# A change to a kernel

A Trainium2 kernel in raw Bass. Each change is traced through the code before it is run; then its result is given, and at the end why.

## The inputs

From the reference program:

~~~python
D_MODEL = 1024
BATCH = 1
SEQ = 512
DEPTH = 1
HEAD_DIM = 64
Q_BLOCK = 128
NSA_Q_HEADS = 8
NSA_KV_GROUPS = 2
NSA_HPG = NSA_Q_HEADS // NSA_KV_GROUPS
CMP_BLOCK = 32
CMP_STRIDE = 16
CMP_HIDDEN = 4 * HEAD_DIM
SLC_BLOCK = 64
N_SELECT = 16
N_LOCAL_FORCED = 2
WIN = 512
DIL_PATTERNS = ((128, 1), (512, 4), (2048, 16))
DIL_HPG = 4
DIL_HEADS = DIL_HPG * len(DIL_PATTERNS)
REL_BUCKETS = 32
REL_MAX_DIST = 2048
N_HEADS_TOTAL = NSA_Q_HEADS + DIL_HEADS
D_FF = 2816
EPS = 1e-6
NEG = -1e30
BIG = 1e30
NSA_Q_W = NSA_Q_HEADS * HEAD_DIM
NSA_KV_W = NSA_KV_GROUPS * HEAD_DIM
DIL_W = DIL_HEADS * HEAD_DIM
PROJ_WIDTHS = (NSA_Q_W, NSA_KV_W, NSA_KV_W, NSA_KV_W, NSA_KV_W, NSA_KV_W, NSA_KV_W,
               3 * NSA_Q_HEADS, DIL_W, DIL_W, DIL_W, D_MODEL, D_MODEL)
PROJ_WIDTH = sum(PROJ_WIDTHS)
BRANCH_A_W = NSA_Q_W
BRANCH_B_W = DIL_HPG * HEAD_DIM
kernel_name = "hybrid_nsa_dilated_macaron_block"
_drawn_inputs = setup_inputs
def setup_inputs(seed: int = 0) -> dict:
    key = jax.random.key(seed)
    ks = jax.random.split(key, 24)
    def w(k, shape, fan_in):
        return jax.random.normal(k, shape, jnp.float32) * fan_in ** -0.5
    def gain(k):
        return 1.0 + 0.05 * jax.random.normal(k, (DEPTH, D_MODEL), jnp.float32)
    L = DEPTH
    return {
        "x": jax.random.normal(ks[0], (BATCH, SEQ, D_MODEL), jnp.float32),
        "ffn1_norm_pre": gain(ks[1]),
        "ffn1_w_gu": w(ks[2], (L, D_MODEL, 2 * D_FF), D_MODEL),
        "ffn1_w_down": w(ks[3], (L, D_FF, D_MODEL), D_FF),
        "ffn1_norm_post": gain(ks[4]),
        "mix_norm_pre": gain(ks[5]),
        "w_in": w(ks[6], (L, D_MODEL, PROJ_WIDTH), D_MODEL),
        "cmp_pos_k": 0.1 * jax.random.normal(ks[7], (L, CMP_BLOCK, HEAD_DIM), jnp.float32),
        "cmp_w1_k": w(ks[8], (L, CMP_BLOCK * HEAD_DIM, CMP_HIDDEN), CMP_BLOCK * HEAD_DIM),
        "cmp_w2_k": w(ks[9], (L, CMP_HIDDEN, HEAD_DIM), CMP_HIDDEN),
        "cmp_pos_v": 0.1 * jax.random.normal(ks[10], (L, CMP_BLOCK, HEAD_DIM), jnp.float32),
        "cmp_w1_v": w(ks[11], (L, CMP_BLOCK * HEAD_DIM, CMP_HIDDEN), CMP_BLOCK * HEAD_DIM),
        "cmp_w2_v": w(ks[12], (L, CMP_HIDDEN, HEAD_DIM), CMP_HIDDEN),
        "w_branch_nsa": w(ks[13], (L, BRANCH_A_W, D_MODEL), BRANCH_A_W),
        "w_branch_dil": w(ks[14], (L, BRANCH_B_W, D_MODEL), BRANCH_B_W),
        "w_out": w(ks[15], (L, D_MODEL, D_MODEL), D_MODEL),
        "mix_norm_post": gain(ks[16]),
        "ffn2_norm_pre": gain(ks[17]),
        "ffn2_w_gu": w(ks[18], (L, D_MODEL, 2 * D_FF), D_MODEL),
        "ffn2_w_down": w(ks[19], (L, D_FF, D_MODEL), D_FF),
        "ffn2_norm_post": gain(ks[20]),
        "rel_bias": 0.1 * jax.random.normal(ks[21], (REL_BUCKETS, N_HEADS_TOTAL), jnp.float32),
    }
def setup_inputs(seed=0):
    import zlib
    import numpy as np
    out = dict(_drawn_inputs(seed))
    spreads = {}
    factors = {'cmp_pos_k': 5.941, 'ffn2_norm_post': 3.745}
    for name, (base, spread) in spreads.items():
        noise = np.random.default_rng([zlib.crc32(name.encode()), seed]).standard_normal(out[name].shape)
        drawn = base * np.exp(spread * noise) if base else spread * noise
        out[name] = __import__('jax').numpy.asarray(drawn.astype(out[name].dtype))
    for name, factor in factors.items():
        out[name] = (out[name] * factor).astype(out[name].dtype)
    return out
~~~

## The kernel

This version passes the check below. Parts that the changes do not touch are left out, as marked.

~~~python
import math
import concourse.bass as bass
import numpy as np
from concourse import mybir
F32 = mybir.dt.float32
F32R = mybir.dt.float32r
ALU = mybir.AluOpType
ACT = mybir.ActivationFunctionType
AX_X = mybir.AxisListType.X
P = 128
S, D, F = 512, 1024, 2816
NT = S // P
KD = D // P
KF = F // P
HD = 64
NSA_H, NSA_G, HPG = 8, 2, 4
DIL_H, SLOTS = 12, 4
CB, CS = 32, 16
NCMP = (S - CB) // CS + 1
CPAD = 32
BUCKETS, MAX_DIST = 32, 2048
EPS = 1e-6
SCALE = HD ** -0.5
MASKED = 1e30
BIGGEST = 3e38
QN = 0
KCMP, VCMP, KSLC, VSLC, KWIN, VWIN = (NSA_H * HD + i * NSA_G * HD for i in range(6))
GN = NSA_H * HD + 6 * NSA_G * HD
QD = GN + 3 * NSA_H
KDL = QD + DIL_H * HD
VDL = KDL + DIL_H * HD
GA = VDL + DIL_H * HD
GB = GA + D
DIL_KEYS = 2 * P
NSA_W = 640
CMP_W = 1024
D0_W = 384
D12_W = 256
NSA_AT, CMP_AT = 0, NSA_W
# ... lines 40 to 42 left out
TAB_W = D2_AT + D12_W
assert TAB_W == 5 * S
BIAS_PARTS = ((0, 1), (2, 3, 4))
BIAS_BANKS = (4, 5, 6, 4, 5)
CMP_ZERO = CB - 1 + CS * (CPAD - 1)
W = 2048
UP, DOWN = KF, KF // 2
FFN1 = 0
PROJ = FFN1 + UP + DOWN
NPROJ, NV, NCOMP = 10, 4, 4
MIX = PROJ + NPROJ
GATE = MIX + NV + NCOMP
NGATE = 8
BDIL = GATE + NGATE
BNSA = BDIL + 1
OUT = BNSA + 2
FFN2 = OUT + 4
STEPS = FFN2 + UP + DOWN
PAIR_PROJ = UP
PAIR_GATE = PAIR_PROJ + NV
PAIR_FFN2 = PAIR_GATE + NGATE
def bucket(d):
    d = np.maximum(d, 0)
    exact = BUCKETS // 2
    large = exact + (np.log(np.maximum(d, exact).astype(np.float32) / np.float32(exact))
                     / np.float32(math.log(MAX_DIST / exact)) * (BUCKETS - exact)).astype(np.int32)
    return np.where(d < exact, d, np.minimum(large, BUCKETS - 1))
# ... lines 70 to 103 left out
def place(row):
    kind, _, t, _ = row
    return (t // 2 * 2 if t % 2 else 4 + t // 2) + (kind == "w") * (1 if t % 2 else 2)
def layer_kernel(nc, x, g1_pre, w1_gu, w1_down, g1_post, gm_pre, w_in, pos_k, cw1_k, cw2_k,
                 pos_v, cw1_v, cw2_v, w_bn, w_bd, w_out, gm_post, g2_pre, w2_gu, w2_down, g2_post,
                 rel, onehot, out):
    DIL, CMP, NSA = units()
    NDU, NNU = len(DIL), len(NSA)
    N0 = NDU + NT
    K = 1024
    ARENA = 207 * K
    base = (nc.sbuf_base + 31) // 32 * 32
    nc.alloc_sbuf_tensor("arena", [P, ARENA], mybir.dt.uint8)
    def at(name, offset, shape, dt=F32):
        return nc.alloc_sbuf_tensor_at(name, [P] + shape, dt, offset=base + offset)
# ... lines 119 to 124 left out
    R = 96 * K
    Y = R + 88 * K
    SM = Y + 16 * K
# ... lines 128 to 146 left out
    v_all = at("v_all", R + 40 * K, [NT, D])
# ... lines 148 to 161 left out
    vb_lo = at("vb_lo", R + 76 * K, [16, 64], F32R)
    blk = at("blk", R + 80 * K, [16, 64])
    kb_hi = at("kb_hi", R + 84 * K, [16, 64], F32R)
    kb_lo = at("kb_lo", R + 88 * K, [16, 64], F32R)
    pair_k = at("pair_k", R + 92 * K, [NSA_G, S])
    pair_v = at("pair_v", R + 96 * K, [NSA_G, S])
    hid_row = at("hid_row", R + 80 * K, [2, 2, P])
    gates_row = at("gates_row", R + 96 * K, [S])
    vc_diag = at("vc_diag", R + 100 * K + 128, [NSA_G, HPG * HD])
    gates = at("gates", R + 102 * K + 128, [NT, NSA_H, 3])
    f_nsa = at("f_nsa", R + 102 * K + 512, [2, 8])
    f_c = at("f_c", R + 102 * K + 640, [NT, 8])
    nm_c = at("nm_c", R + 102 * K + 768, [2, 8])
# ... lines 175 to 189 left out
    o = [SM]
    def small(name, shape, dt=F32):
        t = at(name, o[0], shape, dt)
        o[0] += (4 * int(np.prod(shape)) + 31) // 32 * 32
        assert o[0] <= ARENA
        return t
    sq = small("sq", [S])
    acc = small("acc", [S])
    rb = at("rb", SM, [S])
# ... lines 199 to 201 left out
    ones = small("ones", [P])
# ... lines 203 to 205 left out
    rstd = small("rstd", [NT])
# ... lines 207 to 209 left out
    stat_d = small("stat_d", [16])
    c_p = small("c_p", [4, 2, SLOTS])
    c_n = small("c_n", [NT, 2, SLOTS])
    valid = small("valid", [1])
    warm = small("warm", [1])
    x_ss = small("x_ss", [NT])
    rstd_s = small("rstd_s", [4])
    kc_pad = small("kc_pad", [2 * NSA_G, CPAD])
    ps = nc.alloc_psum_tensor("ps", [P, 8, S], F32)
    vec_dram = nc.dram_tensor("bias_by_distance", [20, TAB_W], F32, kind="Internal").ap()
    rep_n = nc.dram_tensor("bias_rows_sparse", [P, NSA_H, NSA_W], F32, kind="Internal").ap()
    rep_d0 = nc.dram_tensor("bias_rows_dense", [P, SLOTS, D0_W], F32, kind="Internal").ap()
    rep_d1 = nc.dram_tensor("bias_rows_strided4", [P, SLOTS, D12_W], F32, kind="Internal").ap()
    rep_d2 = nc.dram_tensor("bias_rows_strided16", [P, SLOTS, D12_W], F32, kind="Internal").ap()
    rep_c = nc.dram_tensor("bias_rows_compressed", [CPAD, NSA_H, CMP_W], F32, kind="Internal").ap()
    st_dram = nc.dram_tensor("dilated_stats", [S, 16], F32, kind="Internal").ap()
    c_dram = nc.dram_tensor("dilated_weights", [S, 8], F32, kind="Internal").ap()
    sem = lambda name: nc.alloc_semaphore(name)
    raw_loaded = [sem("raw_loaded0"), sem("raw_loaded1")]
    hi_half, g1_loaded = sem("hi_half"), sem("g1_loaded")
    xfT_done, xf_copied, y_copied, o_ready = sem("xfT_done"), sem("xf_copied"), sem("y_copied"), sem("o_ready")
    g_scaled, up_scaled, x_summed = sem("g_scaled"), sem("up_scaled"), sem("x_summed")
# ... lines 232 to 236 left out
    xT_done = sem("xT_done")
    act_read, dve_read = sem("act_read"), sem("dve_read")
    h_ready, hhi_ready, hlo_ready = sem("h_ready"), sem("hhi_ready"), sem("hlo_ready")
    y_done, y_squared, y_summed = sem("y_done"), sem("y_squared"), sem("y_summed")
    ss_done, sd_ready, rstd_ready, rb_ready = sem("ss_done"), sem("sd_ready"), sem("rstd_ready"), sem("rb_ready")
    x_scaled, x_new, x_new_pool, x_squared = sem("x_scaled"), sem("x_new"), sem("x_new_pool"), sem("x_squared")
    xhi_ready, xlo_ready, gates_scaled, gn_scaled, rstd_s_done = (
        sem("xhi_ready"), sem("xlo_ready"), sem("gates_scaled"), sem("gn_scaled"), sem("rstd_s_done"))
    rstd_s_ready = sem("rstd_s_ready")
    oT_done, out_stored = sem("oT_done"), sem("out_stored")
    biases_loaded, bias_n_loaded, cmp_loaded = sem("biases_loaded"), sem("bias_n_loaded"), sem("cmp_loaded")
    wg_loaded, wg_hi_ready, wg_lo_ready = sem("wg_loaded"), sem("wg_hi_ready"), sem("wg_lo_ready")
    gn_done, gates_ready = sem("gn_done"), sem("gates_ready")
    pairs_loaded, blk_ready, bhi_ready, blo_ready = [sem("pair_k_loaded"), sem("pair_v_loaded")], sem("blk_ready"), sem("bhi_ready"), sem("blo_ready")
    hid_ready, c2_done, kc_ready = sem("hid_ready"), sem("c2_done"), sem("kc_ready")
    hidT_done, hidT_ready, g_row_ready, gT_done = sem("hidT_done"), sem("hidT_ready"), sem("g_row_ready"), sem("gT_done")
    s_done, s_biased, p_ready, pT_done, pT_ready, o_read = (
        sem("s_done"), sem("s_biased"), sem("p_ready"), sem("pT_done"), sem("pT_ready"), sem("o_read"))
    yc_ready = sem("yc_ready")
    stats_stored, stats_loaded, e_in, e_ready, c_ready, c_stored, c_loaded = (
        sem("stats_stored"), sem("stats_loaded"), sem("e_in"), sem("e_ready"), sem("c_ready"), sem("c_stored"), sem("c_loaded"))
    w2_loaded = sem("w2_loaded")
    cT_gains = sem("gains_transposed")
    gains_ready = sem("gains_ready")
    o_nsa_read = sem("o_nsa_read")
    pv_done = sem("pv_done")
    odil_scaled, ydT_done, yd_summed, ydhi_ready, ydlo_ready = (
        sem("odil_scaled"), sem("ydT_done"), sem("yd_summed"), sem("ydhi_ready"), sem("ydlo_ready"))
    y_nsa_ready, ynT_done, ynhi_ready, ynlo_ready = sem("y_nsa_ready"), sem("ynT_done"), sem("ynhi_ready"), sem("ynlo_ready")
# ... lines 266 to 271 left out
    MODES = ((0, 0), (0, 1), (1, 0))
# ... lines 273 to 275 left out
    def stat_dil(row):
        _, j, t, _ = row
        g, slot = j // SLOTS, j % SLOTS
        if g == 0:
            return st_0[:, t, 0, slot:slot + 1], st_0[:, t, 1, slot:slot + 1]
        return (st_p[:, t, 2 * (g - 1), slot:slot + 1], st_p[:, t, 2 * (g - 1) + 1, slot:slot + 1])
    def stat_nsa(turn):
        def of(row):
            i = 8 * (turn % 2) + place(row)
            return stat_m[:, i:i + 1], stat_d[:, i:i + 1]
        return of
    def stats_of(u):
        return stat_dil if u < NDU else stat_nsa((u - N0) // 5)
    def paired_views(dst, c):
        out = []
        for h in range(2):
            to = dst[:, c % 2, :].rearrange("p (k h g d) -> p k h g d", h=2, g=2, d=HD)[:, :, h]
            of = ring_raw[:, c % 2, :].rearrange("p (k g h d) -> p k g h d", h=2, g=2, d=HD)[:, :, :, h]
            out.append((to, of))
        return out
    def y_event(p, m):
        if p == 1:
            return (w_used, OUT + m // 2 + 1) if m % 2 else (y_done, KD - 1 + m // 2 + 1)
        first, end = (0, PROJ) if p == 0 else (KD - 1 + 4, STEPS)
        return (y_done, first + m + 1) if m < KD - 1 else (w_used, end)
    FIN = (((0, 4, 0), (1, 5, 0), (2, 6, 0)), ((3, 4, 1), (4, 5, 2)), ((5, 4, 4), (6, 5, 5), (7, 6, 5)))
    def xlo_event(r, m):
        return xlo_ready, KD * r + m + 1
    def x_event(r, m):
        if r in (1, 2):
            return x_new_pool, KD * (r - 1) + m + 1
        return x_new, m + 1
    def square_of(p, m):
        return acc if m == 0 else sq if m % 2 else sq_mix if p == 1 else sq_ffn
    def b_event(m):
        return (b_done, m + 1) if m < KD - 1 else (w_used, BDIL + 1)
    def a_event(m):
        return (a_done, m + 1 - m // 4) if m % 4 < 3 else (w_used, BNSA + m // 4 + 1)
    ALL = DIL + CMP + NSA
    NU = len(ALL)
    block = nc.Block()
    with block:
        @block.sync
        def _(sp):
            for t in range(NT):
                sp.dma_start(x_tok[:, t, :], x[t * P:t * P + P, :]).then_inc(x_loaded[t], 16)
            def load(i, c, first, second):
                if not (isinstance(i, int) and 2 * i + c < 2):
                    sp.wait_ge(lo_ready, 2 * i + (c - 1))
                for dst, src in (first, second):
                    sp.dma_start(dst, src).then_inc(raw_loaded[c % 2], 16)
            def view(c, inner):
                return ring_raw[:, c % 2, :].rearrange("p (k c) -> p k c", c=inner)
            def load_up(w_gu, base, i, u):
                v = view(base + u, 256)
                load(i, base + u,
                     (v[:, :, 0:P], by_k(w_gu[:, bass.ds(i * (2 * P) + u * P, P)])),
                     (v[:, :, P:256], by_k(w_gu[:, bass.ds(i * (2 * P) + (u * P + F), P)])))
            def load_down(w_down, base, i, u):
                v = view(base + u, D)
                load(i, base + u, (v[:, 0, :], w_down[bass.ds(i * (4 * P) + 2 * u * P, P), :]),
                     (v[:, 1, :], w_down[bass.ds(i * (4 * P) + (2 * u + 1) * P, P), :]))
            def load_cols(n, w, c0):
                v = view(n, 256)
                src = by_k(w[:, c0:c0 + 256])
                load(0, n, (v[:, 0:4, :], src[:, 0:4, :]), (v[:, 4:8, :], src[:, 4:8, :]))
            def load_two(n, w, c0, c1):
                v = view(n, 256)
                load(0, n, (v[:, :, 0:P], by_k(w[:, c0:c0 + P])), (v[:, :, P:256], by_k(w[:, c1:c1 + P])))
            def load_ffn(w_gu, w_down, base):
                for u in range(2):
                    load_up(w_gu, base, 0, u)
                with sp.Fori(1, UP // 2) as i:
                    for u in range(2):
                        load_up(w_gu, base, i, u)
                load_down(w_down, base + UP, 0, 0)
                with sp.Fori(0, (DOWN - 1) // 2) as i:
                    for u in range(1, 3):
                        load_down(w_down, base + UP, i, u)
# ... lines 355 to 358 left out
            load_two(PROJ + 3, w_in, KSLC, KWIN)
            for i in range(3):
                load_cols(PROJ + 4 + i, w_in, QD + 256 * i)
            for i in range(3):
                load_cols(PROJ + 7 + i, w_in, KDL + 256 * i)
            for i, w1 in enumerate((cw1_k, cw1_k, cw1_v, cw1_v)):
                if i == 0:
                    load_two(MIX, w_in, VSLC, VWIN)
                else:
                    load_cols(MIX + 2 * i, w_in, VDL + 256 * (i - 1))
                load_cols(MIX + 2 * i + 1, w1[(i % 2) * D:(i % 2) * D + D, :], 0)
            for i in range(NGATE):
                load_cols(GATE + i, w_in, GA + 256 * i)
            v = view(BDIL, D)
            load(0, BDIL, (v[:, 0, :], w_bd[0:P, :]), (v[:, 1, :], w_bd[P:2 * P, :]))
            for i in range(2):
# ... lines 375 to 385 left out
        def _(pool):
            pool.memset(ident[:, :], 0.0).then_inc(consts, 1)
            pool.memset(ones[:, :], 1.0).then_inc(consts, 1)
            pool.memset(eps[:, :], EPS).then_inc(consts, 1)
            pool.memset(valid[:, :], 1.0).then_inc(consts, 1)
# ... lines 391 to 397 left out
            def add_y(r):
                for m in range(KD):
                    pool.wait_ge(x_scaled, KD * (r - 1) + m + 1)
                    pool.tensor_tensor(xres[:, m, :], xres[:, m, :], ysb[:, m, :], ALU.add).then_inc(x_new_pool, 1)
            def sum_squares(r):
                for m in range(1, KD):
                    pool.wait_ge(x_squared, KD * (r - 1) + m + 1)
                    if m > 1:
                        pool.wait_ge(x_summed, (KD - 1) * (r - 1) + m - 1)
                    pool.tensor_tensor(acc[:, :], x_sq[:, 0, :] if m == 1 else acc[:, :], x_sq[:, m, :],
                                       ALU.add).then_inc(x_summed, 1)
# ... lines 409 to 418 left out
            def spread(rows, step, first, width):
                n, heads, w = rows.shape
                return bass.AP(tensor=rows.tensor, offset=first, ap=[[heads * w - step, n], [w, heads], [1, width]])
            add_y(1)
            sum_squares(1)
            pool.wait_ge(w_used, PROJ)
            pool.dma_start(wg_raw[:, :, :], by_k(w_in[:, GN:GN + 24])).then_inc(wg_loaded, 16)
            for dst, w2 in ((w2k[:, :, 0, :], cw2_k), (w2k[:, :, 1, :], cw2_k), (w2v[:, :, :], cw2_v)):
                pool.dma_start(dst, w2.rearrange("(c p) d -> p c d", p=P)).then_inc(w2_loaded, 16)
# ... lines 428 to 430 left out
            for g in range(NSA_G):
                for h in range(HPG):
                    src = bass.AP(tensor=rep_c.tensor, offset=(g * HPG + h) * CMP_W + CMP_ZERO - (CB - 1),
                                  ap=[[NSA_H * CMP_W - CS, CPAD], [1, S]])
                    pool.dma_start(bias_cT[h * CPAD:(h + 1) * CPAD, g, :], src).then_inc(cmp_loaded, 16)
            pool.wait_ge(dve_read, 3)
            for i, pair in enumerate((pair_k, pair_v)):
                for g in range(NSA_G):
                    src = kv4[g * HD:g * HD + HD, i, :]
                    pool.dma_start(pair[0:HD, g, :], src).then_inc(pairs_loaded[i], 16)
                    pool.dma_start(pair[HD:P, g, 0:S - 1], src[:, 1:S]).then_inc(pairs_loaded[i], 16)
            pool.wait_ge(s_done, NDU)
            pool.dma_start(bias_n[:, :, :], spread(rep_n, 1, P - 1, S)).then_inc(bias_n_loaded, 16)
            pool.wait_ge(p_ready, NDU)
            pool.dma_start(st_dram.rearrange("(l r) c -> l (r c)", r=4),
                           st_p[:, :, :, :].rearrange("p a b c -> p (a b c)")).then_inc(stats_stored, 16)
            pool.wait_ge(stats_stored, 16)
            pool.dma_start(st_n[:, :, :, :].rearrange("p t a b -> p t (a b)"),
# ... lines 449 to 457 left out
            for g in range(3):
                for r in range(4):
                    c = e_n[:, 0, r, :] if g == 0 else c_p[:, r, g - 1, :]
                    pool.tensor_tensor(o_dil[:, g, r, :, :], o_dil[:, g, r, :, :],
                                       c.unsqueeze(2).broadcast_to([P, SLOTS, HD]), ALU.mult).then_inc(odil_scaled, 1)
            add_y(2)
            sum_squares(2)
        @block.scalar
        def _(act):
            def hi(i, c, paired=False):
                act.wait_ge(raw_loaded[c % 2], 32 * i + 32 * (c // 2 + 1))
                if not (isinstance(i, int) and 2 * i + c < 2):
                    act.wait_ge(w_used, 2 * i + (c - 1))
                for dst, src in paired_views(ring_hi, c) if paired else [(ring_hi[:, c % 2, :], ring_raw[:, c % 2, :])]:
                    e = act.activation(dst, src, ACT.Copy)
                e.then_inc(hi_ready, 1)
            def hi_halves(n):
                act.wait_ge(raw_loaded[n % 2], 32 * (n // 2 + 1))
                act.wait_ge(w_used, n - 1)
                for half, done in ((slice(0, W // 2), hi_half), (slice(W // 2, W), hi_ready)):
                    act.activation(ring_hi[:, n % 2, half], ring_raw[:, n % 2, half], ACT.Copy).then_inc(done, 1)
            def root(i):
                act.wait_ge(ss_done, i)
                act.activation(sd[:, :], ps[:, 7 if i == 5 else 4 if i % 2 else 6, 0:S:P], ACT.Sqrt, scale=1.0 / D,
                               bias=eps[:, :]).then_inc(sd_ready, 1)
            def warm_root():
                act.wait_ge(consts, 6)
                act.activation(warm[:, :], eps[:, :], ACT.Sqrt, scale=1.0 / D, bias=eps[:, :])
            def round_x(r, g, chunks=range(KD)):
                for m in chunks:
                    act.wait_ge(*x_event(r, m))
                    act.activation(xn_hi[:, m, :], xres[:, m, :], ACT.Copy, scale=gains[:, g, m:m + 1]).then_inc(xhi_ready, 1)
                    if r:
                        act.activation(x_sq[:, m, :], xres[:, m, :], ACT.Square).then_inc(x_squared, 1)
            def take_y(p, m):
                if m == 0:
                    warm_root()
                act.wait_ge(*y_event(p, m))
                if m >= 3:
                    act.wait_ge(y_summed, (KD - 2) * p + m - 2)
                act.activation(square_of(p, m)[:, :], ps[:, m, :], ACT.Square).then_inc(y_squared, 1)
                if p == 2:
                    act.activation(y_gained[:, m, :], ps[:, m, :], ACT.Copy, scale=gains[:, 5, m:m + 1]).then_inc(y_copied, 1)
                else:
                    act.activation(ysb[:, m, :], ps[:, m, :], ACT.Copy)
            def copy_x(part):
                for j, bank, copies in FIN[part]:
                    act.wait_ge(xfT_done, j + 1)
                    act.activation(x_fin[j // NT][:, j % NT, :], ps[:, bank, :], ACT.Copy).then_inc(xf_copied, 1)
            def ffn(base, pair0, h0, p):
                def up(i, u):
                    act.wait_ge(g_scaled, 2 * i + (h0 + u + 1))
                    act.activation(silu_g[:, u, :], silu_g[:, u, :], ACT.Silu).then_inc(act_read, 1)
                    if p == 2 and isinstance(i, int) and u == 1:
                        copy_x(2)
                    if not (isinstance(i, int) and 2 * i + u == 0):
                        hi(i, base + u + 2)
                    act.wait_ge(h_ready, 2 * i + (h0 + u + 1))
                    act.activation(hT_hi[:, bass.ds(i * (2 * S) + u * S, S)], h_f32[:, u, :], ACT.Copy).then_inc(hhi_ready, 1)
                if p:
                    copy_x(0)
# ... lines 519 to 522 left out
                for u in range(2):
                    up(0, u)
                    for c in BIAS_PARTS[u] if p == 0 else ():
                        act.wait_ge(vec_mm, c + 1)
                        act.activation(bias_vec[0:20, c * S:c * S + S], ps[0:20, BIAS_BANKS[c], :], ACT.Copy,
                                       scale=-1.0).then_inc(vec_copied, 1)
                with act.Fori(1, UP // 2) as i:
                    for u in range(2):
# ... lines 531 to 555 left out
            act.wait_ge(x_sums, NT)
            act.activation(sd[:, :], x_ss[:, :], ACT.Sqrt, scale=1.0 / D, bias=eps[:, :]).then_inc(sd_ready, 1)
            hi(0, 1)
            ffn(FFN1, 0, 0, 0)
# ... lines 560 to 563 left out
            for i in range(NPROJ):
# ... lines 565 to 567 left out
                if i == 1:
                    act.wait_ge(wg_loaded, 16)
                    act.activation(wg_hi[:, :, :], wg_raw[:, :, :], ACT.Copy).then_inc(wg_hi_ready, 1)
                if i in (6, 8):
                    act.wait_ge(blk_ready, 2 if i == 6 else 4)
                    act.activation((kb_hi if i == 6 else vb_hi)[:, :, :], blk[:, :, :], ACT.Copy).then_inc(bhi_ready, 1)
            for i in range(NV):
                n = MIX + 2 * i
                act.wait_ge(w_used, n + 1)
                hi_halves(n + 2)
                if i == 2:
                    act.wait_ge(rstd_s_ready, 1)
                for t in range(2):
                    e = act.activation(v_all[:, t, 256 * i:256 * i + 256], ps[:, 2 * ((MIX + i) % 2), t * 256:t * 256 + 256],
                                       ACT.Copy, scale=(rstd if i < 2 else rstd_s)[:, t:t + 1])
                e.then_inc(act_read, 1)
                act.wait_ge(w_used, n + 2)
                hi_halves(n + 3)
                if i % 2:
                    act.activation(hid_row[0:64, i // 2, :, :].rearrange("p c j -> p (c j)"), ps[0:64, 4 + i // 2, 0:256],
                                   ACT.Silu).then_inc(hid_ready, 1)
            def exps(u):
# ... lines 590 to 594 left out
                if NDU <= u < N0:
                    act.activation(p_sb[:, u % 2, 0:256], s_sb[:, u % 2, 0:256], ACT.Exp, scale=-1.0).then_inc(p_ready, 1)
                    return
                c0 = 0
# ... lines 599 to 605 left out
            def take_o(u):
                act.wait_ge(pv_done, u + 1)
                _, j, r0, _ = ALL[u][0]
                rows = len(ALL[u])
                act.activation(o_dil[:, j // SLOTS, r0:r0 + rows, j % SLOTS, :],
                               heads2(ps[:, 5 + u % 2, 0:HD * rows]), ACT.Copy).then_inc(o_read, 1)
            for u in range(NU):
                exps(u)
                if u == 5:
                    act.wait_ge(gn_scaled, 1)
                    act.activation(gates_row[0:24, :], gates_row[0:24, :], ACT.Sigmoid).then_inc(g_row_ready, 1)
                if 3 <= u < NDU + 3:
                    take_o(u - 3)
                if u == N0 + 8:
                    act.wait_ge(e_in, 1)
                    act.activation(e_n[:, :, :, :], e_n[:, :, :, :], ACT.Exp, scale=-1.0).then_inc(e_ready, 1)
            act.wait_ge(y_nsa_ready, 1)
            for i in range(NGATE):
                n = GATE + i
                act.wait_ge(gates_scaled, i + 1)
                both = sig[:, 2 * i:2 * i + 2, :].rearrange("p a b -> p (a b)")
                act.activation(both, both, ACT.Sigmoid).then_inc(act_read, 1)
                hi(0, n + 2)
                if i == 4:
                    for c in range(2):
                        act.wait_ge(yd_summed, 3 * (c + 1))
                        act.activation(yd_hi[:, c, :], yd[:, c, :], ACT.Copy).then_inc(ydhi_ready, 1)
                if i == 6:
                    for c in range(4):
                        act.wait_ge(ynT_done, c + 1)
                        act.activation(yn_hi[:, c, :], ps[:, 4 + c, :], ACT.Copy).then_inc(ynhi_ready, 1)
            hi(0, BDIL + 2)
            for i in range(2):
                for m in range(4 * i, 4 * i + 4):
                    act.wait_ge(merged, m + 1)
                    act.activation(xn_hi[:, m, :], mrg[:, m % 2, 1, :], ACT.Copy).then_inc(mhi_ready, 1)
                hi(0, BNSA + i + 2)
            for i in range(4):
# ... lines 644 to 652 left out
        def _(dve):
            chained = [0]
            def chain(instruction):
                chained[0] += 1
                instruction.then_inc(dve_chain, 1)
                dve.wait_ge(dve_chain, chained[0])
            def lo(i, c, paired=False):
                dve.wait_ge(hi_ready, 2 * i + (c + 1))
                whole = [(ring_lo[:, c % 2, :], ring_raw[:, c % 2, :])]
                rounded = [ring_hi[:, c % 2, :]]
                if paired:
                    whole, rounded = paired_views(ring_lo, c), [dst for dst, _ in paired_views(ring_hi, c)]
                for (dst, src), r in zip(whole, rounded):
                    e = dve.tensor_tensor(dst, src, f32(r), ALU.subtract)
                e.then_inc(lo_ready, 1)
            def lo_halves(n, count):
                for half, ready, at in ((slice(0, W // 2), hi_half, count), (slice(W // 2, W), hi_ready, n + 1)):
                    dve.wait_ge(ready, at)
                    e = dve.tensor_tensor(ring_lo[:, n % 2, half], ring_raw[:, n % 2, half], f32(ring_hi[:, n % 2, half]), ALU.subtract)
                e.then_inc(lo_ready, 1)
            def invert(i):
                dve.wait_ge(sd_ready, i + 1)
                dve.reciprocal(rstd[:, :], sd[:, :]).then_inc(rstd_ready, 1)
                dve.wait_ge(rb_ready, i + 1)
            def lo_x(r, g, m):
                dve.wait_ge(xhi_ready, KD * r + m + 1)
                dve.scalar_tensor_tensor(out=xn_lo[:, m, :], in0=xres[:, m, :], scalar=gains[:, g, m:m + 1],
                                         in1=f32(xn_hi[:, m, :]), op0=ALU.mult, op1=ALU.subtract).then_inc(xlo_ready, 1)
            def sum_y(p, m):
                dve.wait_ge(y_squared, KD * p + m + 1)
                if m >= 2:
                    dve.wait_ge(y_summed, (KD - 2) * p + m - 1)
                dve.tensor_tensor(acc[:, :], acc[:, :], square_of(p, m)[:, :], ALU.add).then_inc(y_summed, 1)
            def add_y(p, g, then):
                invert(2 * p + 1)
                for m in range(KD + 1):
                    if m < KD:
                        dve.scalar_tensor_tensor(out=ysb[:, m, :], in0=ysb[:, m, :], scalar=gains[:, g, m:m + 1],
                                                 in1=ps[:, 5, :], op0=ALU.mult, op1=ALU.mult).then_inc(x_scaled, 1)
                    if m >= 2:
                        then(m - 2)
                then(KD - 1)
# ... lines 695 to 752 left out
            dve.wait_ge(sd_ready, 1)
            dve.reciprocal(rstd[:, :], sd[:, :]).then_inc(rstd_ready, 1)
            dve.wait_ge(cT_gains, 2)
            chain(dve.tensor_copy(gains[:, 1:6, :].rearrange("p a b -> p (a b)"), ps[:, 6, KD:6 * KD]))
# ... lines 757 to 767 left out
            chain(dve.tensor_copy(rb[:, :], ps[:, 7, :]))
            def take(dst, n, scale, strided):
                for c in range(2):
                    to, of, by = dst[:, c, :], ps[:, 2 * (n % 2) + c, :], rb[:, :]
                    if strided:
                        to = to.rearrange("p (r l) -> p l r", r=4)
                        of, by = of.rearrange("p (l r) -> p l r", r=4), by.rearrange("p (l r) -> p l r", r=4)
                    e = dve.scalar_tensor_tensor(out=to, in0=of, scalar=scale, in1=by, op0=ALU.mult, op1=ALU.mult)
                e.then_inc(dve_read, 1)
            def blocks(i, pair):
                dve.wait_ge(pairs_loaded[i], 64)
# ... lines 779 to 810 left out
                    b_hi, b_lo = (kb_hi, kb_lo) if i == 6 else (vb_hi, vb_lo)
                    dve.wait_ge(bhi_ready, (i - 4) // 2)
                    dve.tensor_tensor(b_lo[:, :, :], blk[:, :, :], f32(b_hi[:, :, :]), ALU.subtract).then_inc(blo_ready, 1)
            for i in range(NV):
                n = MIX + 2 * i
                dve.wait_ge(w_used, n + 1)
                if i == 0:
                    dve.wait_ge(rstd_s_done, 1)
                    dve.tensor_copy(rstd_s[:, :], ps[:, 6, 0:4]).then_inc(rstd_s_ready, 1)
                if i == 2:
                    dve.wait_ge(rstd_s_ready, 1)
                for t in (2, 3):
                    e = dve.tensor_scalar(v_all[:, t, 256 * i:256 * i + 256], ps[:, 2 * ((MIX + i) % 2) + 1, (t - 2) * 256:(t - 1) * 256],
                                          (rstd if i < 2 else rstd_s)[:, t:t + 1], None, ALU.mult)
                e.then_inc(dve_read, 1)
                lo_halves(n + 2, 2 * i + 1)
                lo_halves(n + 3, 2 * i + 2)
            dve.wait_ge(hidT_done, 1)
            dve.tensor_copy(hid_k[:, :, :].rearrange("p c n -> p (c n)"), ps[:, 6, 0:P])
            for g in range(NSA_G):
# ... lines 831 to 837 left out
                dve.tensor_copy(kc_pad[rows, g, :], ps[rows, 5, g * CPAD:g * CPAD + CPAD])
            for h in range(HPG):
                rows = slice(h * CPAD, (h + 1) * CPAD)
                e = dve.tensor_copy(vc_diag[rows, :, h * HD:h * HD + HD], heads2(ps[rows, 5, P:2 * P]))
            e.then_inc(kc_ready, 1)
            dve.wait_ge(gn_done, 1)
            dve.tensor_tensor(gates_row[0:24, :], ps[0:24, 7, :], rb[0:24, :], ALU.mult).then_inc(gn_scaled, 1)
            def bias_of(row):
                kind, h, t, keys = row
                if kind == "d0":
                    return bias_d0[:, h, DIL_KEYS - P * len(keys):DIL_KEYS]
                if kind == "d12":
                    return bias_d12[:, h - SLOTS, :]
                return bias_n[:, h, S - P * len(keys):S]
# ... lines 852 to 872 left out
            def take_pT(u):
                dve.wait_ge(pT_done, u + 1)
                if u >= 2:
                    dve.wait_ge(pv_done, u - 1)
                w = P * sum(len(row[3]) for row in ALL[u])
                dve.tensor_copy(pT_sb[:, u % 2, 0:w], ps[:, 3 + u % 2, 0:w]).then_inc(pT_ready, 1)
# ... lines 879 to 881 left out
            def cmp_sums(t):
                u = NDU + t
                dve.wait_ge(p_ready, u + 1)
                chain(dve.tensor_reduce(den_c[:, :], by_head(p_sb[:, u % 2, 0:256]), AX_X, ALU.add))
            def cmp_factors(t):
                chain(dve.reciprocal(den_c[:, :], den_c[:, :]))
                chain(dve.tensor_tensor(f_c[:, t, :], den_c[:, :], gates[:, t, :, 0], ALU.mult))
                if t == 0:
                    chain(dve.tensor_scalar(f_c[:, t, :], f_c[:, t, :], valid[:, :], None, ALU.mult))
            def cmp_out(t):
                dve.wait_ge(pv_done, NDU + t + 1)
                dve.tensor_tensor(y_nsa[:, t, :, :], heads2(ps[:, 7 - t % 2, :]), spread_head(f_c[:, t, :], HD),
                                  ALU.mult).then_inc(yc_ready, 1)
            def take_head(turn):
                h = turn // 2 + HPG * (turn % 2)
# ... lines 897 to 916 left out
            def dil_weights():
                dve.wait_ge(stats_loaded, 16)
                st = lambda g, k: st_0[:, :, k, :] if g == 0 else st_n[:, :, 2 * (g - 1) + k, :]
                chain(dve.tensor_tensor(w_n[:, :, :], st(0, 0), st(1, 0), ALU.min))
                chain(dve.tensor_tensor(w_n[:, :, :], w_n[:, :, :], st(2, 0), ALU.min))
                for g in range(3):
                    e = dve.tensor_tensor(e_n[:, g, :, :], st(g, 0), w_n[:, :, :], ALU.subtract)
                e.then_inc(e_in, 1)
            def dil_norm():
                st = lambda g, k: st_0[:, :, k, :] if g == 0 else st_n[:, :, 2 * (g - 1) + k, :]
                dve.wait_ge(e_ready, 1)
                chain(dve.tensor_tensor(w_n[:, :, :], e_n[:, 0, :, :], st(0, 1), ALU.mult))
                for g in (1, 2):
                    chain(dve.tensor_tensor(st(g, 1), e_n[:, g, :, :], st(g, 1), ALU.mult))
                    chain(dve.tensor_tensor(w_n[:, :, :], w_n[:, :, :], st(g, 1), ALU.add))
                chain(dve.reciprocal(w_n[:, :, :], w_n[:, :, :]))
                for g in (1, 2):
                    dve.tensor_tensor(c_n[:, :, g - 1, :], e_n[:, g, :, :], w_n[:, :, :], ALU.mult)
                dve.tensor_tensor(e_n[:, 0, :, :], e_n[:, 0, :, :], w_n[:, :, :], ALU.mult).then_inc(c_ready, 1)
# ... lines 936 to 1030 left out
        def _(pe):
            def part(kind, slot, k0, width):
                return ring[kind][:, slot, k0:k0 + width]
            def cols_step(slot, norm=None, between={}):
                for k in range(KD):
                    if k in between:
                        between[k]()
                    if norm is not None:
                        pe.wait_ge(*xlo_event(norm, k))
                    for c in range(2):
                        for i, (a, b) in enumerate(MODES):
                            e = pe.matmul(ps[:, 2 * slot + c, :], part(a, slot, k * 256 + c * P, P), xn[b][:, k, :],
                                          start=(k == 0 and i == 0), stop=(k == KD - 1 and i == 2))
                e.then_inc(w_used, 1)
            def keep_warm(n, bank):
                for _ in range(n):
                    pe.matmul(ps[:, bank, 0:P], ident[:, :], ident[:, :], start=True, stop=True)
            def column_sums(bank, src, first, last):
                for t in range(NT):
                    e = pe.matmul(ps[:, bank, t * P:t * P + P], src[:, t * P:t * P + P], ones[:, :],
                                  start=(first and t == 0), stop=last, skip_group_check=True)
                return e
            def spread_rstd(i, bank, warm):
                keep_warm(warm, 6 if i == 0 else 3)
                pe.wait_ge(rstd_ready, i + 1)
                for t in range(NT):
                    e = pe.matmul(ps[:, bank, t * P:t * P + P], rstd[:, t:t + 1].broadcast_to([P, P]), ident[:, :],
                                  start=True, stop=True)
                e.then_inc(rb_ready, 1)
            def transpose_gains():
                pe.wait_ge(gains_loaded, 112)
                pe.transpose(ps[:, 6, 0:80], gains_row[0:80, :], ident[0:80, 0:80]).then_inc(cT_gains, 1)
            def x_by_token(part):
                for j, bank, copies in FIN[part]:
                    if copies:
                        pe.wait_ge(xf_copied, copies)
                    for c in range(4):
                        e = pe.transpose(ps[:, bank, c * P:c * P + P],
                                         xres[:, j // NT * 4 + c, j % NT * P:j % NT * P + P], ident[:, :])
                    e.then_inc(xfT_done, 1)
            def sum_x(r):
                pe.wait_ge(x_summed, (KD - 1) * r)
                if r == 2:
                    pe.wait_ge(xf_copied, 3)
                column_sums(6, acc[:, :], True, True).then_inc(ss_done, 1)
            def sum_squares(p, bank):
                pe.wait_ge(y_summed, (KD - 2) * (p + 1))
                column_sums(bank, acc[:, :], True, False)
                pe.wait_ge(y_squared, KD * (p + 1))
                column_sums(bank, square_of(p, KD - 1)[:, :], False, True).then_inc(ss_done, 1)
            def norm_y(p):
                sum_squares(p, 4)
                spread_rstd(2 * p + 1, 5, 3)
                keep_warm(8, 3)
            def ffn(base, pair0, h0, p, norm):
                def up(i, u):
                    pe.wait_ge(lo_ready, 2 * i + (base + u + 1))
                    if not (isinstance(i, int) and 2 * i + u < 2):
                        pe.wait_ge(up_scaled, 2 * i + (h0 + u - 1))
                    first = isinstance(i, int) and i == 0
                    cols_step((base + u) % 2, norm if first and u == 0 else None,
                              {3: lambda: x_by_token(1), 4: lambda: sum_x(2), 6: lambda: spread_rstd(4, 7, 0)} if first and u == 1 and p else
                              {4: transpose_gains, 7: lambda: spread_rstd(0, 7, 0)} if first and u == 0 and not p else {})
# ... lines 1094 to 1108 left out
                for u in range(2):
# ... lines 1110 to 1112 left out
                    if p == 0:
                        pe.wait_ge(small_loaded, 32)
                        pe.wait_ge(tab_ready, 1)
                        for c in BIAS_PARTS[u]:
                            if c >= 3:
                                pe.wait_ge(vec_copied, c - 2)
                            pe.matmul(ps[0:20, BIAS_BANKS[c], :], tab[0:BUCKETS + 1, :], onehot_sb[0:BUCKETS + 1, c * S:c * S + S],
                                      start=True, stop=True).then_inc(vec_mm, 1)
                with pe.Fori(1, UP // 2) as i:
                    for u in range(2):
# ... lines 1123 to 1151 left out
            def proj(i, u):
                pe.wait_ge(lo_ready, 2 * i + (PROJ + u + 1))
                first = isinstance(i, int) and i == 0
                if not first:
                    pe.wait_ge(dve_read, 2 * i + (u - 1))
                cols_step((PROJ + u) % 2, 1 if first and u == 0 else None,
                          {4: lambda: sum_x(1), 6: lambda: spread_rstd(2, 7, 0)} if first and u else {})
# ... lines 1159 to 1170 left out
                for l in range(8):
                    for q, (a, b) in enumerate(MODES):
                        e = pe.matmul(ps[0:64, 4 + kv, 0:256], blocks[b][:, 8 * (i % 2) + l, :], part(a, n % 2, l * 256, 256),
                                      start=(i % 2 == 0 and l == 0 and q == 0), stop=(i % 2 == 1 and l == 7 and q == 2),
                                      skip_group_check=True)
                e.then_inc(w_used, 1)
            for r in range(4):
                e = pe.matmul(ps[:, 6, r:r + 1], rb[0:1, r:S:4], ones[0:1, 0:1], start=True, stop=True)
            e.then_inc(rstd_s_done, 1)
            for i in range(NV):
                n = MIX + 2 * i
                pair = 2 * ((MIX + i) % 2)
                pe.wait_ge(lo_ready, n + 1)
                pe.wait_ge(act_read, PAIR_PROJ + i - 1)
                pe.wait_ge(dve_read, NPROJ + i - 1)
                for t in range(NT):
                    tokens = slice(t * P, t * P + P) if i < 2 else slice(t, S, 4)
                    for k in range(KD):
                        for q, (a, b) in enumerate(MODES):
                            e = pe.matmul(ps[:, pair + t // 2, (t % 2) * 256:(t % 2) * 256 + 256],
                                          xn[b][:, k, tokens], part(a, n % 2, k * 256, 256),
                                          start=(k == 0 and q == 0), stop=(k == KD - 1 and q == 2))
                e.then_inc(w_used, 1)
# ... lines 1194 to 1218 left out
            def widen(row):
                kind, h, t, _ = row
                if (kind, t) == ("w", 0) or h == DIL_H - 1:
                    return 0, 0
                return (HD, 0) if (kind, t) == ("w", 2) else (0, HD)
# ... lines 1224 to 1261 left out
            def transposes(u):
                pe.wait_ge(p_ready, u + 1)
                if u >= 2:
                    pe.wait_ge(pT_ready, u - 1)
                n = sum(len(row[3]) for row in ALL[u])
                for x in range(n):
                    e = pe.transpose(ps[:, 3 + u % 2, x * P:x * P + P], p_sb[:, u % 2, x * P:x * P + P], ident[:, :])
                e.then_inc(pT_done, 1)
            def values(u):
# ... lines 1271 to 1294 left out
                e.then_inc(pv_done, 1)
            pe.wait_ge(dve_read, NPROJ + NV)
            pe.wait_ge(act_read, PAIR_GATE)
            for i in range(NU + 3):
                if i == 8:
# ... lines 1300 to 1307 left out
                if i < NU:
                    scores(i)
                if 2 <= i < NU + 2:
                    transposes(i - 2)
                u = i - 3
                if u >= 0:
                    if 2 <= u < NDU:
                        pe.wait_ge(o_read, u - 1)
                    if u == N0 + 5:
                        pe.wait_ge(yc_ready, NT)
                    if u >= N0 + 10 and (u - N0) % 5 == 0:
                        pe.wait_ge(o_nsa_read, (u - N0) // 5 - 1)
                    values(u)
            pe.wait_ge(s_biased, NU)
            pe.wait_ge(pT_ready, NU)
            def gate_pair(i):
                for u in range(2):
                    pe.wait_ge(lo_ready, 2 * i + (GATE + u + 1))
                    pe.wait_ge(act_read, 2 * i + (PAIR_GATE + u - 1))
                    cols_step((GATE + u) % 2)
            with pe.Fori(0, 2) as i:
# ... lines 1329 to 1353 left out
            for m in range(KD):
# ... lines 1355 to 1360 left out
                e.then_inc(b_done if m < KD - 1 else w_used, 1)
            pe.wait_ge(act_read, PAIR_FFN2)
            for m in range(KD):
                n = BNSA + m // 4
# ... lines 1365 to 1390 left out
            def y_by_token(j):
                for c in range(4):
                    e = pe.transpose(ps[:, j, c * P:c * P + P], y_gained[:, j // NT * 4 + c, j % NT * P:j % NT * P + P], ident[:, :])
                e.then_inc(oT_done, 1)
# ... lines 1395 to 1403 left out
INPUTS = ["x", "ffn1_norm_pre", "ffn1_w_gu", "ffn1_w_down", "ffn1_norm_post", "mix_norm_pre", "w_in",
# ... lines 1405 to 1407 left out
def kernel(**inputs):
# ... lines 1409 to 1418 left out
    for name, a in arrays.items():
        args.append(nc.dram_tensor(name, a.shape, mybir.dt.from_np(a.dtype), kind="ExternalInput").ap())
    args.append(nc.dram_tensor("out", (S, D), F32, kind="ExternalOutput").ap())
# ... lines 1422 to 1425 left out
~~~

## The check

Each version is built for the chip and then run in the instruction-level simulator with its race detector on. The run must end, and the outputs must be finite and agree with the reference within bounds. A version can fail by a data race, a semaphore race, a deadlock, NaN or inf, wrong values, a read of memory that it has not written, or a refusal by the build. The simulator fills memory that was never written with NaN and refuses most reads of bytes that still belong to an earlier tile.

## Change 1, to the kernel above

~~~diff
--- before.py
+++ after.py
@@ -165,6 +165,7 @@
     kb_lo = at("kb_lo", R + 88 * K, [16, 64], F32R)
     pair_k = at("pair_k", R + 92 * K, [NSA_G, S])
     pair_v = at("pair_v", R + 96 * K, [NSA_G, S])
+    v_nat = at("v_nat", R + 92 * K, [NT, 2 * 256])
     hid_row = at("hid_row", R + 80 * K, [2, 2, P])
     gates_row = at("gates_row", R + 96 * K, [S])
     vc_diag = at("vc_diag", R + 100 * K + 128, [NSA_G, HPG * HD])
@@ -213,7 +214,6 @@
     valid = small("valid", [1])
     warm = small("warm", [1])
     x_ss = small("x_ss", [NT])
-    rstd_s = small("rstd_s", [4])
     kc_pad = small("kc_pad", [2 * NSA_G, CPAD])
     ps = nc.alloc_psum_tensor("ps", [P, 8, S], F32)
     vec_dram = nc.dram_tensor("bias_by_distance", [20, TAB_W], F32, kind="Internal").ap()
@@ -222,6 +222,7 @@
     rep_d1 = nc.dram_tensor("bias_rows_strided4", [P, SLOTS, D12_W], F32, kind="Internal").ap()
     rep_d2 = nc.dram_tensor("bias_rows_strided16", [P, SLOTS, D12_W], F32, kind="Internal").ap()
     rep_c = nc.dram_tensor("bias_rows_compressed", [CPAD, NSA_H, CMP_W], F32, kind="Internal").ap()
+    v_dram = nc.dram_tensor("strided_values", [S, 2 * 256], F32, kind="Internal").ap()
     st_dram = nc.dram_tensor("dilated_stats", [S, 16], F32, kind="Internal").ap()
     c_dram = nc.dram_tensor("dilated_weights", [S, 8], F32, kind="Internal").ap()
     sem = lambda name: nc.alloc_semaphore(name)
@@ -240,9 +241,8 @@
     y_done, y_squared, y_summed = sem("y_done"), sem("y_squared"), sem("y_summed")
     ss_done, sd_ready, rstd_ready, rb_ready = sem("ss_done"), sem("sd_ready"), sem("rstd_ready"), sem("rb_ready")
     x_scaled, x_new, x_new_pool, x_squared = sem("x_scaled"), sem("x_new"), sem("x_new_pool"), sem("x_squared")
-    xhi_ready, xlo_ready, gates_scaled, gn_scaled, rstd_s_done = (
-        sem("xhi_ready"), sem("xlo_ready"), sem("gates_scaled"), sem("gn_scaled"), sem("rstd_s_done"))
-    rstd_s_ready = sem("rstd_s_ready")
+    xhi_ready, xlo_ready, gates_scaled, gn_scaled = (
+        sem("xhi_ready"), sem("xlo_ready"), sem("gates_scaled"), sem("gn_scaled"))
     oT_done, out_stored = sem("oT_done"), sem("out_stored")
     biases_loaded, bias_n_loaded, cmp_loaded = sem("biases_loaded"), sem("bias_n_loaded"), sem("cmp_loaded")
     wg_loaded, wg_hi_ready, wg_lo_ready = sem("wg_loaded"), sem("wg_hi_ready"), sem("wg_lo_ready")
@@ -256,6 +256,7 @@
     stats_stored, stats_loaded, e_in, e_ready, c_ready, c_stored, c_loaded = (
         sem("stats_stored"), sem("stats_loaded"), sem("e_in"), sem("e_ready"), sem("c_ready"), sem("c_stored"), sem("c_loaded"))
     w2_loaded = sem("w2_loaded")
+    v_stored, v_loaded = sem("v_stored"), sem("v_loaded")
     cT_gains = sem("gains_transposed")
     gains_ready = sem("gains_ready")
     o_nsa_read = sem("o_nsa_read")
@@ -293,6 +294,8 @@
             of = ring_raw[:, c % 2, :].rearrange("p (k g h d) -> p k g h d", h=2, g=2, d=HD)[:, :, :, h]
             out.append((to, of))
         return out
+    def v_of(i, t):
+        return v_nat[:, t, 256 * i:256 * i + 256] if i < 2 else v_all[:, t, 256 * (i - 2):256 * (i - 1)]
     def y_event(p, m):
         if p == 1:
             return (w_used, OUT + m // 2 + 1) if m % 2 else (y_done, KD - 1 + m // 2 + 1)
@@ -362,10 +365,10 @@
             for i in range(3):
                 load_cols(PROJ + 7 + i, w_in, KDL + 256 * i)
             for i, w1 in enumerate((cw1_k, cw1_k, cw1_v, cw1_v)):
-                if i == 0:
-                    load_two(MIX, w_in, VSLC, VWIN)
+                if i == 2:
+                    load_two(MIX + 2 * i, w_in, VSLC, VWIN)
                 else:
-                    load_cols(MIX + 2 * i, w_in, VDL + 256 * (i - 1))
+                    load_cols(MIX + 2 * i, w_in, VDL + (256 * (i + 1) if i < 2 else 0))
                 load_cols(MIX + 2 * i + 1, w1[(i % 2) * D:(i % 2) * D + D, :], 0)
             for i in range(NGATE):
                 load_cols(GATE + i, w_in, GA + 256 * i)
@@ -439,6 +442,11 @@
                     src = kv4[g * HD:g * HD + HD, i, :]
                     pool.dma_start(pair[0:HD, g, :], src).then_inc(pairs_loaded[i], 16)
                     pool.dma_start(pair[HD:P, g, 0:S - 1], src[:, 1:S]).then_inc(pairs_loaded[i], 16)
+            pool.wait_ge(act_read, PAIR_PROJ + 2)
+            pool.wait_ge(dve_read, NPROJ + 2)
+            pool.dma_start(v_dram.rearrange("(t p) c -> p t c", p=P), v_nat[:, :, :]).then_inc(v_stored, 16)
+            pool.wait_ge(v_stored, 16)
+            pool.dma_start(v_all[:, :, 512:1024], v_dram.rearrange("(l r) c -> l r c", r=4)).then_inc(v_loaded, 16)
             pool.wait_ge(s_done, NDU)
             pool.dma_start(bias_n[:, :, :], spread(rep_n, 1, P - 1, S)).then_inc(bias_n_loaded, 16)
             pool.wait_ge(p_ready, NDU)
@@ -575,11 +583,9 @@
                 n = MIX + 2 * i
                 act.wait_ge(w_used, n + 1)
                 hi_halves(n + 2)
-                if i == 2:
-                    act.wait_ge(rstd_s_ready, 1)
                 for t in range(2):
-                    e = act.activation(v_all[:, t, 256 * i:256 * i + 256], ps[:, 2 * ((MIX + i) % 2), t * 256:t * 256 + 256],
-                                       ACT.Copy, scale=(rstd if i < 2 else rstd_s)[:, t:t + 1])
+                    e = act.activation(v_of(i, t), ps[:, 2 * ((MIX + i) % 2), t * 256:t * 256 + 256],
+                                       ACT.Copy, scale=rstd[:, t:t + 1])
                 e.then_inc(act_read, 1)
                 act.wait_ge(w_used, n + 2)
                 hi_halves(n + 3)
@@ -814,14 +820,9 @@
             for i in range(NV):
                 n = MIX + 2 * i
                 dve.wait_ge(w_used, n + 1)
-                if i == 0:
-                    dve.wait_ge(rstd_s_done, 1)
-                    dve.tensor_copy(rstd_s[:, :], ps[:, 6, 0:4]).then_inc(rstd_s_ready, 1)
-                if i == 2:
-                    dve.wait_ge(rstd_s_ready, 1)
                 for t in (2, 3):
-                    e = dve.tensor_scalar(v_all[:, t, 256 * i:256 * i + 256], ps[:, 2 * ((MIX + i) % 2) + 1, (t - 2) * 256:(t - 1) * 256],
-                                          (rstd if i < 2 else rstd_s)[:, t:t + 1], None, ALU.mult)
+                    e = dve.tensor_scalar(v_of(i, t), ps[:, 2 * ((MIX + i) % 2) + 1, (t - 2) * 256:(t - 1) * 256],
+                                          rstd[:, t:t + 1], None, ALU.mult)
                 e.then_inc(dve_read, 1)
                 lo_halves(n + 2, 2 * i + 1)
                 lo_halves(n + 3, 2 * i + 2)
@@ -841,6 +842,7 @@
                 e = dve.tensor_copy(vc_diag[rows, :, h * HD:h * HD + HD], heads2(ps[rows, 5, P:2 * P]))
             e.then_inc(kc_ready, 1)
             dve.wait_ge(gn_done, 1)
+            dve.wait_ge(v_stored, 16)
             dve.tensor_tensor(gates_row[0:24, :], ps[0:24, 7, :], rb[0:24, :], ALU.mult).then_inc(gn_scaled, 1)
             def bias_of(row):
                 kind, h, t, keys = row
@@ -1174,9 +1176,6 @@
                                       start=(i % 2 == 0 and l == 0 and q == 0), stop=(i % 2 == 1 and l == 7 and q == 2),
                                       skip_group_check=True)
                 e.then_inc(w_used, 1)
-            for r in range(4):
-                e = pe.matmul(ps[:, 6, r:r + 1], rb[0:1, r:S:4], ones[0:1, 0:1], start=True, stop=True)
-            e.then_inc(rstd_s_done, 1)
             for i in range(NV):
                 n = MIX + 2 * i
                 pair = 2 * ((MIX + i) % 2)
@@ -1184,7 +1183,7 @@
                 pe.wait_ge(act_read, PAIR_PROJ + i - 1)
                 pe.wait_ge(dve_read, NPROJ + i - 1)
                 for t in range(NT):
-                    tokens = slice(t * P, t * P + P) if i < 2 else slice(t, S, 4)
+                    tokens = slice(t * P, t * P + P)
                     for k in range(KD):
                         for q, (a, b) in enumerate(MODES):
                             e = pe.matmul(ps[:, pair + t // 2, (t % 2) * 256:(t % 2) * 256 + 256],
@@ -1311,6 +1310,8 @@
                     transposes(i - 2)
                 u = i - 3
                 if u >= 0:
+                    if u == 2 * (SLOTS - 1):
+                        pe.wait_ge(v_loaded, 16)
                     if 2 <= u < NDU:
                         pe.wait_ge(o_read, u - 1)
                     if u == N0 + 5:
~~~

### Trace

1. The diff, hunk by hunk.
- `v_nat` is new at R+92K, `[NT, 512]` F32, which is 4*512*4 = 8192 bytes.
- `rstd_s` leaves the small area, so `kc_pad` moves down 32 bytes.
- `v_dram` `[512, 512]` is a new internal DRAM tensor.
- `rstd_s_done` and `rstd_s_ready` go; `v_stored` and `v_loaded` come.
- `v_of(i, t)` picks `v_nat` for i<2 and `v_all` for i>=2.
- Sync: the weight order at MIX+2i changes.
- Pool: two DMAs and three waits are added after the pair loads.
- ACT and DVE: destinations and scales change in the NV loop, and the `rstd_s` waits go.
- DVE: `dve.wait_ge(v_stored, 16)` is added before the `gates_row` write.
- PE: four matmuls into bank 6 go; tokens become contiguous for every i; a `v_loaded` wait is added at u == 6.

2. Do the columns still land under the right names? The old order was i=0 VSLC|VWIN to v_all 0:256, i=1 VDL to 256:512, i=2 VDL+256 to 512:768, i=3 VDL+512 to 768:1024. In the new one, i=0 loads VDL+256*1 into `v_nat` 0:256, and i=1 loads VDL+512 into 256:512. Trip i=2 runs `load_two` and writes v_all 0:256; i=3 loads VDL+0 and writes v_all 256:512. The DMA puts v_nat 0:512 at v_all 512:1024, so VDL+256 is at 512 and VDL+512 at 768. The layout is the same.

3. Ring accounting. Both `load_two` and `load_cols` call `load` once with two pieces, giving 32 on `raw_loaded[c % 2]`. Both fill `view(n, 256)` with k rows of 256 columns. The consumer's `part(a, n % 2, k * 256, 256)` fits either.

4. Token order. `v_nat[p, t]` holds token 128t+p, because tokens are now `slice(t * P, t * P + P)`. The store uses "(t p) c -> p t c", so v_dram row 128t+p is that token. The load uses "(l r) c -> l r c" with r=4, so `v_all[l, r]` is token 4l+r. The old `slice(t, S, 4)` put token t+4p at partition p. They are equal. Both sides of the load have shape [128, 4, 512], and the inner run is 2 KiB.

5. Scale. Natural tokens need `rstd[:, t:t+1]`, which indexes token 128t+p, as the old i<2 trips did. ACT already reads `rstd` at i=0. The next printed rewrite of `rstd` is `invert` for the following norm, long after these trips. Multiplying before the permutation gives the value that `rstd_s` gave after it.

6. What went with the removed block? PE read `rb[0:1, ...]`, DVE waited on `rstd_s_done`, and ACT waited on `rstd_s_ready` at i=2. DVE still waits `w_used, n + 1` before touching ps, and ACT too. Bank 6 is next written for the transpose that `hidT_done` announces. No remaining printed line leaned on the removed semaphores.

7. Bytes under `v_nat`: R+92K to R+100K, covering all of `pair_k` (92-96K) and `pair_v` (96-100K), and `gates_row` (96-98K). `kb_lo` ends at 92K; `vc_diag` starts at 100K+128. Can ACT write `v_nat` while DVE still reads a pair? ACT waits `blk_ready, 4` at i == 8 of the projection loop, before NV. The body of `blocks` is left out in part, but it opens with `pairs_loaded[i], 64`, and its counts 2 and 4 match one pair each. DVE reads the pairs and writes `v_nat` t=2,3 itself, and its own `bhi_ready` wait at i == 8, whose increment ACT makes behind `blk_ready, 4`, shows it that those reads are complete. The pair DMAs are complete by `pairs_loaded`.

8. Does the store see finished data? `act_read` is 22 after the first FFN, and the NV trips add one each: 24 = PAIR_PROJ+2 follows ACT's i=1. `dve_read` is 10 after the projections, so NPROJ+2 = 12 follows DVE's i=1. Each increment sits on the second write, and the engine is in order. All four t blocks and both column halves are written before the store.

9. Store to load through DRAM: the Trainium skill's DMA page says two DMAs are not ordered by their queue, only by the full completion count. `pool.wait_ge(v_stored, 16)` stands between them. One DMA increments `v_stored`, so 16 has a single meaning for Pool and DVE alike.

10. Does reuse of `v_nat` wait for the store? `gates_row` is written by DVE after `dve.wait_ge(v_stored, 16)`. ACT's sigmoid on it waits `gn_scaled`. Score and probability buffers written later come behind the same DVE point. Between the NV loop and that wait the printed DVE writes are to `hid_k`, `kc_pad` and `vc_diag`; `kc_pad` is in SM and `vc_diag` is above 100K, while the address of `hid_k` is left out.

11. Does the load into `v_all` 512:1024 arrive too early for an old tenant? It can now run during trip i=2; before, ACT and DVE wrote those bytes after the matmuls of i=2 (512:768) and i=3 (768:1024). Every 4 KiB row of `v_all` already had its 0:512 half written at i=0 and i=1 in the old order, so a large tenant was dead by then. ACT and DVE concurrently write only columns 0:512, which are disjoint bytes. The remaining placements are in left-out lines.

12. PE readers. Lower columns are covered by `dve_read, NPROJ + NV` = 14 and `act_read, PAIR_GATE` = 26. Upper columns need `v_loaded` before the first strided `values(u)`. The wait is at u == 6. The `units` function is left out. Dense rows with one or two key blocks make 7 blocks per head against a 512-wide bank, so two units a head; four heads take units 0 to 7 if they come first. With that order the wait precedes strided use by two units; all later units follow it in PE order.

13. A cycle? PE at i = 9 needs `v_loaded`. Pool reaches it after `dve_read` 12 and `act_read` 24, both before PE's unit loop, and its `s_done` wait comes after the load. DVE's `v_stored` wait depends on the same early counts. Nothing in the chain needs units 6 or later, so it cannot close on itself.

14. Forecast. Semantics, counts and orders agree in every printed line. The riskiest new access is the load into `v_all` columns 512:1024, closed for its source by `pool.wait_ge(v_stored, 16)` and for its reader by `pe.wait_ge(v_loaded, 16)`. Residual doubt is a race from the left-out unit order or from a left-out tenant of R+92K to R+100K. A pass is expected.

Verdict before the run: it passes the check (chance of passing: 80 in 100).

### Result

The version passed the check. It also gave the right result on a Trainium2 chip.

## Why change 1 passed

A near version failed with a data race:

~~~text
RaceCondition: Single-core race (core 0)
WRITE(gates_row_98) without proper synchronization with prior op READ(v_nat_96) that updates v_stored to 16, but this WRITE only waited on v_stored >= 0. The prior op is SDMA packets on SWDGE queue 0 (qPoolDynamic) engines 0,1,2,3,4,5,6,7,8,9,10,11,12,13,14,15 (#31 on engine 0).
Prior Instruction I-522 :  PL DMACopy wait:S[dve_read]>=12 out=[dt.float32@strided_values_set:[[512, 128], [65536, 4], [1, 512]]] in=[dt.float32@v_nat_96_set:[[2048, 128], [512, 4], [1, 512]]] queue=qPoolDynamic mode=Copy oob_is_err=True cce_op=AluOpType.bypass single_packet=False ant_dge_precooked=False  update:S[v_stored]+=16
[cut]
~~~

From that version to this one:

~~~diff
--- before.py
+++ after.py
@@ -843,4 +843,5 @@
             e.then_inc(kc_ready, 1)
             dve.wait_ge(gn_done, 1)
+            dve.wait_ge(v_stored, 16)
             dve.tensor_tensor(gates_row[0:24, :], ps[0:24, 7, :], rb[0:24, :], ALU.mult).then_inc(gn_scaled, 1)
             def bias_of(row):
@@ -1310,5 +1311,5 @@
                 u = i - 3
                 if u >= 0:
-                    if u == 2 * SLOTS:
+                    if u == 2 * (SLOTS - 1):
                         pe.wait_ge(v_loaded, 16)
                     if 2 <= u < NDU:
~~~

The easiest place to break is memory reuse. `v_nat` spans R+92K to R+100K, and `gates_row` at R+96K, 2048 bytes long, lies exactly on its t=2 row. The Pool store reads that row asynchronously, and `gn_done` says nothing about the store. What keeps it right is `dve.wait_ge(v_stored, 16)` before the `gates_row` write. The near version lacked that line. Its message names the store I-522 reading `v_nat` and a write of `gates_row` that "only waited on v_stored >= 0"; the writer is likely the DVE `tensor_tensor`. The rule comes from the message. The DMA page agrees that only the full completion count shows the DMA has finished.

The other differing line likely matters too, though the printed message does not name it. `widen` returns `(0, HD)` for most rows. Dense head 3 has its values in columns 448:512, so a widened operand likely reaches 512:576, which the DMA now fills. With two units a head, head 3 starts at unit 6, which is `2 * (SLOTS - 1)`. The body of `values` is left out, so this is likely.

The rest holds in printed lines: v_dram row 128t+p goes back as token 4l+r, the store waits for `act_read` 24 and `dve_read` 12, and the load waits for `v_stored` 16.

The trace in hindsight. The forecast was right. Step 10 decided it: it placed `gates_row` behind `v_stored`, the order that the near version lacked. Step 12 is likely false where it says that the upper columns need `v_loaded` only "before the first strided `values(u)`": `widen` adds HD columns, so dense head 3, from unit 6, likely already reads 512:576. In its assumed order the wait does come two units before the strided heads, but the margin to the first read of the upper columns is then zero units. Step 12's unit order, step 11's "a large tenant was dead by then" and step 10's claim about score and probability buffers rested on left-out lines or inference. The simulator pass settles, for the simulator, the doubts about those tenants and the unit order; the chip run shows a right result there.

To carry over. When a buffer that a DMA reads shares bytes with a later buffer, check that the later writer waits for that DMA's full count. When a DMA takes over part of a tile, check widened reads of the neighbouring columns as well as the named ones.
